# A change to a kernel

A Trainium2 kernel in Tile for eight cores. Each change is traced through the code before it is run; then its result is given, and at the end why.

## The inputs

From the reference program:

~~~python
D_MODEL = 1024
BATCH = 1
SEQ = 512
DEPTH = 1
GDN_HEADS = 4
GDN_HEAD_DIM = 128
GDN_WIDTH = GDN_HEADS * GDN_HEAD_DIM
CONV_WIDTH = 4
GDN_CHUNK = 64
DSA_HEADS = 4
DSA_HEAD_DIM = 128
DSA_WIDTH = DSA_HEADS * DSA_HEAD_DIM
Q_RANK = 256
KV_RANK = 256
IDX_HEADS = 16
IDX_DIM = 64
IDX_TOPK_MAX = 256
Q_BLOCK = 128
REL_BUCKETS = 32
REL_MAX_DIST = 1024
PEER_HEADS = 8
PEER_KEYS = 128
PEER_EXPERTS = PEER_KEYS * PEER_KEYS
PEER_KEY_DIM = 256
PEER_TOPK = 16
PEER_BLOCK = 128
MIX_WIDTH = GDN_WIDTH + DSA_WIDTH
IN_SPLIT_SIZES = (GDN_WIDTH, GDN_WIDTH, GDN_WIDTH, GDN_WIDTH, GDN_HEADS, GDN_HEADS,
                  Q_RANK, KV_RANK, IDX_DIM, IDX_HEADS)
IN_WIDTH = sum(IN_SPLIT_SIZES)
EPS = 1e-6
F32 = jnp.float32
kernel_name = "hybrid_gdn_dsa_peer_block"
~~~

## The kernel

This version passes the check below. Parts that the changes do not touch are left out, as marked.

~~~python
import math
import numpy as np
import ml_dtypes
import concourse.bass as bass
from contextlib import ExitStack
from concourse import mybir
F32 = mybir.dt.float32
BF16 = mybir.dt.bfloat16
U32 = mybir.dt.uint32
AF = mybir.ActivationFunctionType
OP = mybir.AluOpType
AX = mybir.AxisListType
RG = [list(range(8))]
NEG = -1.0e30
EPS = 1e-6
LNEXP = "natural_log_exp_and_others"
REGIONS = [(0, 1, 0, 16), (1, 1, 16, 8), (2, 2, 24, 5), (4, 4, 34, 3), (8, 8, 46, 1)]
NCAND = 54
# ... lines 19 to 21 left out
def _bf(a):
    return np.ascontiguousarray(np.asarray(a, np.float32).astype(ml_dtypes.bfloat16))
# ... lines 24 to 30 left out
def _const_tables():
    i = np.arange(128)
    r, c = i[:, None], i[None, :]
    ident = (r == c).astype(np.float32)
# ... lines 35 to 38 left out
    for L in (8, 16, 32, 64):
# ... lines 40 to 46 left out
    cf = {"identf": ident, "triu": (r <= c).astype(np.float32), "onesf": np.ones((128, 128))}
# ... lines 48 to 50 left out
    code = np.zeros(NCAND, np.uint32)
# ... lines 52 to 55 left out
    cu = np.concatenate([np.arange(128, dtype=np.uint32), code])
    cu = np.ascontiguousarray(np.broadcast_to(cu[None], (128, 128 + NCAND)))
# ... lines 58 to 62 left out
def _bucket_onehot():
# ... lines 64 to 74 left out
    return _bf(e)
def kernel(tc, ins, outs):
    nc = tc.nc
    V, S, G, T, Q = nc.vector, nc.scalar, nc.gpsimd, nc.tensor, nc.sync
    pid = nc.sync.partition_id()
    hd = nc.s_assert_within(pid >> 1, 0, 3)
    pidg = nc.gpsimd.partition_id()
    hdg = nc.s_assert_within(pidg >> 1, 0, 3)
    cbn, OB, cfn, OF, cun, cmn = _const_tables()
    cb_d = nc.inline_tensor(cbn, name="cst_b")
    cf_d = nc.inline_tensor(cfn, name="cst_f")
# ... lines 86 to 91 stand in the diff
        P0 = top.enter_context(tc.sbuf_pool(name="persist", bufs=1))
        PSG = top.enter_context(tc.psum_pool(name="psg", bufs=3))
        PSD = top.enter_context(tc.psum_pool(name="psd", bufs=3))
        PU = top.enter_context(tc.psum_pool(name="pu", bufs=2))
        def pg_(shape, dt=F32):
            return PSG.tile(shape, dt, name="psg", tag="psg")
        def pd_(shape, dt=F32):
            return PSD.tile(shape, dt, name="psd", tag="psd")
        def sb(pool, shape, dt, name):
            return pool.tile(shape, dt, name=name)
        cb = sb(P0, list(cbn.shape), BF16, "cb")
        cf = sb(P0, list(cfn.shape), F32, "cf")
        cu = sb(P0, list(cun.shape), U32, "cu")
        def CB(k):
            o, w = OB[k]
            return cb[:, o:o + w]
        def CF(k):
            o, w = OF[k]
            return cf[:, o:o + w]
# ... lines 111 to 114 left out
        S.preload_act_table_set(LNEXP)
        PE_ = top.enter_context(tc.sbuf_pool(name="early", bufs=1))
        wd = PE_.tile([128, 8, 600], BF16, name="wd", offset=0)
        wqi = PE_.tile([128, 2, 1024], BF16, name="wqi", offset=9600)
        wqd = PE_.tile([128, 2, 16, 2, 64], BF16, name="wqd", offset=13696)
        wg = PE_.tile([128, 8, 384], BF16, name="wg", offset=21888)
        hx = PE_.tile([128, 8, 8, 64], BF16, name="hx", offset=28032)
        wq = PE_.tile([128, 8, 2048], BF16, name="wq", offset=0)
        vexp = PE_.tile([128, 16, 1024], BF16, name="vexp", offset=0)
        kT = sb(P0, [128, 16, 128], BF16, "kT")
# ... lines 125 to 132 stand in the diff
        PRL = MS.enter_context(tc.sbuf_pool(name="stream", bufs=3))
        PD2 = MS.enter_context(tc.sbuf_pool(name="d2", bufs=8))
        PG1 = MS.enter_context(tc.sbuf_pool(name="g1", bufs=16))
        def m(shape, dt, name):
            return sb(PM, shape, dt, name)
        def d2(shape, dt, name):
# ... lines 139 to 208 stand in the diff
        r1b = m([128, 64], F32, "r1b")
        rsq(r1b[:], pr1[:], 1024.0)
# ... lines 211 to 286 stand in the diff
        cqT = m([128, 2, 64], F32, "cqT")
        for b in range(2):
            V.scalar_tensor_tensor(cqT[:, b, :], pcv2[:, b, :], gq[:, b:b + 1], crs[:, 0, :], OP.mult, OP.mult)
        cqh = m([128, 2, 64], BF16, "cqh")
# ... lines 291 to 311 stand in the diff
        V.memset(pvz[:, 0:3], 0.0)
        zr = d2([64, 512], F32, "zr")
        qT = m([128, 512], BF16, "qT")
# ... lines 315 to 320 stand in the diff
                T.matmul(pj[:].rearrange("p (r t) -> p r t", r=8), lhsT=wg[:, k, j * 128:(j + 1) * 128], rhs=hx[:, :, k, :], start=(k == 0), stop=(k == 7))
            return pj
        def conv(j, dst):
            pcv = pg_([128, 512])
            for i in range(4):
                T.matmul(pcv[:], lhsT=dg[:, j * 4 + i, :], rhs=pp[:, j, i:i + 512], start=(i == 0), stop=(i == 3))
# ... lines 327 to 347 stand in the diff
            V.tensor_scalar(xab[pr_, 4:8], gv[pr_, f, 1, :], -1.0, None, OP.mult)
        xm = m([128, 8], F32, "xm")
        V.tensor_scalar(xm[:], xab[:], 0.0, None, OP.max)
        xa = m([128, 8], F32, "xa")
        V.scalar_tensor_tensor(xa[:], xm[:], -2.0, xab[:], OP.mult, OP.add)
        S.activation(xa[:], xa[:], AF.Exp)
        S.activation(xa[:], xa[:], AF.Ln, bias=onec[:])
        sp = m([128, 8], F32, "sp")
# ... lines 356 to 361 stand in the diff
        gc = m([128, 8], F32, "gc")
        V.tensor_copy(gc[:], pgt[:])
        Gc, Gt, lnb = gc[:, 0:4], gc[:, 4:8], sp[:, 4:8]
        GN = m([128, 4], F32, "GN")
        V.tensor_scalar(GN[:], Gc, -1.0, None, OP.mult)
        GL = m([128, 4], F32, "GL")
# ... lines 368 to 376 stand in the diff
                T.matmul(pss[:, j * 4 + t:j * 4 + t + 1], lhsT=sq[:, j, t * 128:(t + 1) * 128], rhs=CB("ones")[:, 0:1], start=True, stop=True)
        lnr = m([128, 8], F32, "lnr")
        S.activation(lnr[:], pss[:], AF.Ln, bias=epsc[:])
        bs = m([128, 4], F32, "bs")
        FA = m([128, 4], F32, "FA")
        FQ = m([128, 4], F32, "FQ")
        V.scalar_tensor_tensor(FA[:], lnr[:, 4:8], -0.5, GL[:], OP.mult, OP.add)
        V.scalar_tensor_tensor(bs[:], lnr[:, 4:8], -0.5, GN[:], OP.mult, OP.add)
        V.scalar_tensor_tensor(FQ[:], lnr[:, 0:4], -0.5, GQ[:], OP.mult, OP.add)
# ... lines 386 to 405 left out
        I_ = CB("ident")
        def mm4(terms):
            p = pg_([128, 4, 128])
            for t in range(4):
                for n, (l, r) in enumerate(terms):
                    la = l[:, t, :] if l is not None else I_
                    ra = r[:, t, :] if r is not None else I_
                    T.matmul(p[:, t, :], lhsT=la, rhs=ra, start=(n == 0), stop=(n == len(terms) - 1))
            return p
        def ev(p, name, eng, scale=None):
            d = g1k([128, 4, 128], BF16, name)
            if eng is S:
                S.activation(d[:], p[:], AF.Copy, scale=(1.0 if scale is None else scale))
            elif scale is None:
                V.tensor_copy(d[:], p[:])
            else:
                V.tensor_scalar(d[:], p[:], scale, None, OP.mult)
            return d
# ... lines 424 to 426 left out
        X = g1k([128, 4, 128], BF16, "X")
# ... lines 428 to 431 left out
        Ao = {}
        for L in (8, 16, 32, 64):
# ... lines 434 to 446 left out
        Y = ev(mm4([(P1T, X4), (None, P1)]), "Y8", V)
# ... lines 448 to 463 left out
        pkn = pg_([128, 4, 128], BF16)
        for t in range(4):
            T.transpose(pkn[:, t, :], kTt[:, t * 128:(t + 1) * 128], I_)
        kbg = m([128, 4, 128], BF16, "kbg")
        ktl = m([128, 4, 128], BF16, "ktl")
        V.tensor_tensor(kbg[:], pkn[:], sc[:, 0:4].unsqueeze(2).to_broadcast([128, 4, 128]), OP.mult)
        V.tensor_tensor(ktl[:], pkn[:], sc[:, 4:8].unsqueeze(2).to_broadcast([128, 4, 128]), OP.mult)
        pvn = pg_([128, 4, 64], BF16)
        for t in range(4):
            T.transpose(pvn[:, t, :], vT[:, t * 128:(t + 1) * 128], CB("ident")[0:64, 0:64])
# ... lines 474 to 480 stand in the diff
            Y = Yn
        WTn = ev(mm4([(kbg, Y)]), "WTn", S, -1.0)
        osq = m([64, 512], BF16, "osq")
        a2i = m([64, 8, 128], BF16, "a2i")
        a2o = m([64, 8, 128], BF16, "a2o")
        Sf = None
        Sb = None
        for t in range(4):
            pvw = pg_([128, 64])
            T.matmul(pvw[:], lhsT=Y[:, t, :], rhs=vb[:, t, :], start=True, stop=(t == 0))
# ... lines 491 to 505 left out
            po = pg_([64, 128])
# ... lines 507 to 509 left out
            S.activation(osq[:, t * 128:(t + 1) * 128], po[:], AF.Square)
            V.tensor_tensor(a2i[:, 2 * t:2 * t + 2, 0:64], po[:].rearrange("p (a b) -> p a b", a=2), zg[:, t * 128:(t + 1) * 128].rearrange("p (a b) -> p a b", a=2), OP.mult)
            if t < 3:
                Sf, Sb = Sn, Sbn
# ... lines 514 to 520 stand in the diff
        a2v = a2o[:].rearrange("p (h f) c -> p h f c", f=2)
        oss = m([64, 4, 64], F32, "oss")
        V.tensor_tensor(oss[:], a2v[:, :, 0, 64:128], a2v[:, :, 1, 64:128], OP.add)
        rsq(oss[:], oss[:], 128.0)
# ... lines 525 to 543 stand in the diff
            lw = qst[:, 2 * hp:2 * hp + 2, :].rearrange("p a b -> p (a b)")
            T.matmul(pi[:], lhsT=lw, rhs=ago[:, :, 128:192], start=True, stop=False)
            T.matmul(pi[:], lhsT=lw, rhs=ago[:, :, 192:256], start=False, stop=True)
# ... lines 547 to 579 stand in the diff
            T.matmul(pf[:], lhsT=relb[:, :], rhs=eb[:, c2 * 512:(c2 + 1) * 512], start=True, stop=True)
            ft = PRL.tile([4, 512], BF16, name="ft", tag="pb")
            S.copy(ft[:], pf[:])
            Q.dma_start(out=ftab[:, c2 * 512:(c2 + 1) * 512], in_=ft[:])
        fap = ftab[:, :]
        for h in range(4):
            Q.dma_start(out=btile[(h % 2) * 64:(h % 2) * 64 + 64, h // 2, :], in_=bass.AP(fap.tensor, 448 + h * 1024 - pid * 64, [[1, 64], [1, 512]]))
        wkT = d2([128, 4, 2, 128], BF16, "wkT")
        pkt = pd_([128, 8, 128], BF16)
        for h in range(4):
# ... lines 590 to 597 stand in the diff
                T.matmul(pqh[:, h, :], lhsT=wqu[:, b, h * 128:(h + 1) * 128], rhs=cqh[:, b, :], start=(b == 0), stop=(b == 1))
        qh = m([128, 4, 64], BF16, "qh")
        S.activation(qh[:], pqh[:], AF.Copy, scale=128.0 ** -0.5)
        pqq = pd_([128, 2, 256])
# ... lines 602 to 604 left out
        qq = m([128, 2, 256], BF16, "qq")
        S.copy(qq[:], pqq[:])
        ckn = d2([128, 4, 256], BF16, "ckn")
        for b in range(2):
            pn = pd_([128, 4, 128], BF16)
# ... lines 610 to 629 stand in the diff
            ptp = pd_([128, 4, 128], BF16)
            for kb in range(4):
                T.transpose(ptp[:, kb, :], pb[:, kb * 128:(kb + 1) * 128], I_)
            S.copy(pTt[:, :, pr2 * 128:(pr2 + 1) * 128], ptp[:])
        ppc = pd_([128, 2, 256])
        for b in range(2):
# ... lines 636 to 653 stand in the diff
            for h in range(4):
                T.matmul(px2[:, db, :], lhsT=woB[:, h, db * 128:(db + 1) * 128], rhs=obT[:, h, :], start=(n == 0), stop=False)
                n += 1
            for h in range(4):
                T.matmul(px2[:, db, :], lhsT=woA[:, h, db * 128:(db + 1) * 128], rhs=oa[:, h, :], start=False, stop=(h == 3))
        V.tensor_tensor(x2T[:], px2[:], xoT[:], OP.add)
        sq2 = g1k([128, 8, 64], BF16, "sq2")
        S.activation(sq2[:], x2T[:], AF.Square)
        pn2 = pd_([128, 64])
        for db in range(8):
            T.matmul(pn2[:], lhsT=CB("ones"), rhs=sq2[:, db, :], start=(db == 0), stop=(db == 7))
        r2 = m([128, 64], F32, "r2")
        rsq(r2[:], pn2[:], 1024.0)
        x2g = d2([128, 8, 64], F32, "x2g")
# ... lines 668 to 699 stand in the diff
            for j in range(8):
                hs = hf * 8 + j
# ... lines 702 to 709 stand in the diff
            ps2 = pd_([128, 2, 128])
            for h4 in range(4):
                h = hh * 4 + h4
                for sd in range(2):
                    T.matmul(ps2[h4 * 32:(h4 + 1) * 32, sd, :], lhsT=qy[:, 2 * h + sd, p2 * 32:(p2 + 1) * 32], rhs=kT[:, sd * 8 + h, :], start=True, stop=True, tile_position=(0, h4 * 32))
            spk = PR.tile([128, 2, 128], F32, name="spk")
            V.scalar_tensor_tensor(spk[:].bitcast(U32), ps2[:].bitcast(U32), 0xFFFFFF80, cu[:, 0:128].unsqueeze(1).to_broadcast([128, 2, 128]), OP.bitwise_and, OP.bitwise_or)
# ... lines 717 to 758 left out
        for p2 in range(2):
# ... lines 760 to 766 left out
            for p1 in range(2):
# ... lines 768 to 775 left out
                for t4 in range(4):
# ... lines 777 to 780 left out
                    S.copy(gsrc[:, :, t4 * 4:t4 * 4 + 4].rearrange("j c t -> j t c"), pg[:])
                p = p2 * 2 + p1
                gdst = sb(PP, [128, 8, 256], BF16, "gdst%d" % p)
                with tc.collective(replica_groups=RG, shared_outs=[gdst[:]], sems=1) as cc:
                    (rs_,) = cc.sems
                    cc.remote_dma_broadcast_einops(gdst[:], gsrc[:].rearrange("j (c i) t -> j c (i t)", c=8), remote_sem=rs_, rearrange="R p S f -> S p R f")
                    cc.wait_inc(rs_, 16, acquire=[gdst[:]])
                Gd.append(gdst)
        for e in range(16):
            pa = PU.tile([128, 8, 64], F32, name="pu")
# ... lines 791 to 797 stand in the diff
            a_ = act[:].rearrange("j i (r q) -> j i r q", r=8)[:, :, :, p * 16:(p + 1) * 16]
            g_ = Gd[p][:].rearrange("j r (i t) -> j i r t", t=16)
            for i in range(16):
                V.tensor_tensor(ag[:, i], a_[:, i], g_[:, i], OP.mult)
            ysrc = PR.tile([128, 8, 8, 16], BF16, name="ysrc")
            for hf in range(2):
                py = pg_([128, 4, 128])
                for d in range(4):
                    db = hf * 4 + d
# ... lines 807 to 813 left out
            with tc.collective(replica_groups=RG, shared_outs=[yd[:]], sems=1) as cc:
                (rs_,) = cc.sems
                cc.remote_dma_broadcast_einops(yd[:], ysrc[:].rearrange("p s d t -> p s (d t)"), remote_sem=rs_, rearrange="R p S f -> S p R f")
                cc.wait_inc(rs_, 16, acquire=[yd[:]])
# ... lines 818 to 839 left out
            with tc.collective(replica_groups=RG, shared_outs=[odst[:]], sems=1) as cc:
                (rs_,) = cc.sems
                cc.remote_dma_broadcast_einops(odst[:], osrc[:], remote_sem=rs_, repeat="R p f -> S p R f")
                cc.wait_inc(rs_, 16, acquire=[odst[:]])
            Q.dma_start(out=out_v[p], in_=odst[:])
~~~

## The check

Each version is built for the chip and then run in the instruction-level simulator with its race detector on. The run must end, and the outputs must be finite and agree with the reference within bounds. A version can fail by a data race, a semaphore race, a deadlock, NaN or inf, wrong values, a read of memory that it has not written, or a refusal by the build. The simulator fills memory that was never written with NaN and refuses most reads of bytes that still belong to an earlier tile. Tile gives a tile its slot at its first write; tiles of one tag take their slots in the order in which the code first writes them, while other ready work may be reordered; a deadlock over slots is found when the kernel is built.

## Change 1, to the kernel above

~~~diff
--- before.py
+++ after.py
@@ -86,6 +86,7 @@
     cu_d = nc.inline_tensor(cun, name="cst_u")
     cm_d = nc.inline_tensor(cmn, name="cst_causal")
     eb_d = nc.inline_tensor(_bucket_onehot(), name="cst_bucket")
+    oh_d = nc.inline_tensor(_bf(np.broadcast_to(np.eye(4).reshape(1, 16), (128, 16))), name="cst_onehot")
     ftab = nc.dram_tensor("ftab", [4, 1024], BF16)
     top = ExitStack()
     with top:
@@ -125,8 +126,10 @@
         UT = sb(P0, [128, 8, 2048], BF16, "UT")
         h2T = sb(P0, [128, 8, 64], BF16, "h2T")
         x2T = sb(P0, [128, 8, 64], F32, "x2T")
-        vTa = sb(P0, [128, 14], F32, "vTa")
-        vTb = sb(P0, [128, 29], F32, "vTb")
+        vTa = sb(P0, [128, 8], F32, "vTa")
+        vTc = sb(P0, [128, 6], F32, "vTc")
+        vTb = sb(P0, [128, 13], F32, "vTb")
+        vTd = sb(P0, [128, 16], F32, "vTd")
         MS = ExitStack()
         PM = MS.enter_context(tc.sbuf_pool(name="mixer", bufs=1))
         PUN = MS.enter_context(tc.sbuf_pool(name="ustage", bufs=4))
@@ -139,70 +142,93 @@
             return PD2.tile(shape, dt, name=name, tag="d2")
         def g1k(shape, dt, name):
             return PG1.tile(shape, dt, name=name, tag="g1")
+        SYNC = mybir.DependencyInfo(mybir.DependencyClass.Sync, mybir.DependencyReason.DATA)
+        bulk = []
+        def after(ins, prior):
+            tc.add_manual_dep(ins.ins, prior.ins.name, SYNC, reason="paced load")
+            return ins
+        def bulk_load(out, in_, depth=3):
+            d = Q.dma_start(out=out, in_=in_)
+            if len(bulk) >= depth:
+                after(d, bulk[-depth])
+            bulk.append(d)
+            return d
         x2d = ins["x"][0]
         w_in = ins["w_in"][0].rearrange("(k p) c -> p k c", p=128)
+        cw = ins["conv_w"][0]
         xo = d2([64, 1024], BF16, "xo")
-        vra = m([14, 128], BF16, "vra")
-        vrb = m([29, 128], BF16, "vrb")
+        vrl = m([8, 128], BF16, "vrl")
+        vra = m([6, 128], BF16, "vra")
+        vrb = m([13, 128], BF16, "vrb")
+        vrd = m([16, 128], BF16, "vrd")
+        alr = m([128, 2], BF16, "alr")
+        relb = m([33, 4], BF16, "relb")
+        etile = sb(P0, [128, 16], F32, "etile")
         V.memset(vrb[:], 0.0)
+        V.memset(relb[:], NEG)
+        V.memset(etile[:], math.e)
         Q.dma_start(out=xo[:], in_=x2d[bass.ds(pid * 64, 64), :])
         S.dma_start(out=cb[:], in_=cb_d[:, :])
-        S.dma_start(out=vra[0:8, :], in_=ins["ln1_g"][0].rearrange("(k p) -> k p", p=128))
-        Q.dma_start(out=wd[:], in_=w_in[:, :, 2048:2648])
-        Q.dma_start(out=cf[:], in_=cf_d[:, :])
-        G.dma_start(out=vra[8:10, :], in_=ins["q_norm_g"][0].rearrange("(k p) -> k p", p=128))
-        G.dma_start(out=vra[10:12, :], in_=ins["kv_norm_g"][0].rearrange("(k p) -> k p", p=128))
-        for j in range(2):
-            G.dma_start(out=vra[12:13, 64 * j:64 * j + 64], in_=ins["idx_ln_g"][0:1, :])
-            G.dma_start(out=vra[13:14, 64 * j:64 * j + 64], in_=ins["idx_ln_b"][0:1, :])
-        wg2 = w_in[:, :, 0:1024].rearrange("p k (g c) -> p k g c", g=2)
-        for g in range(2):
-            Q.dma_start(out=wg[:, :, g * 128:(g + 1) * 128], in_=w_in[:, :, bass.ds(hd * 128 + g * 512, 128)])
-        Q.dma_start(out=wg[:, :, 256:320], in_=w_in[:, :, bass.ds(pid * 64 + 1536, 64)])
-        Q.dma_start(out=wg[:, :, 320:384], in_=w_in[:, :, bass.ds(pid * 64 + 1024, 64)])
-        cw = ins["conv_w"][0]
+        S.dma_start(out=vrl[:], in_=ins["ln1_g"][0].rearrange("(k p) -> k p", p=128))
+        S.dma_start(out=vra[0:2, :], in_=ins["q_norm_g"][0].rearrange("(k p) -> k p", p=128))
+        S.dma_start(out=vra[2:4, :], in_=ins["kv_norm_g"][0].rearrange("(k p) -> k p", p=128))
+        for row, nm in ((4, "idx_ln_g"), (5, "idx_ln_b")):
+            S.dma_start(out=vra[row:row + 1, :].rearrange("o (j d) -> o j d", j=2), in_=ins[nm][0:1, :].unsqueeze(1).to_broadcast([1, 2, 64]))
+        Q.dma_start(out=wd[:, 0:4, :], in_=w_in[:, 0:4, 2048:2648])
+        Q.dma_start(out=wd[:, 4:8, :], in_=w_in[:, 4:8, 2048:2648])
         G.dma_start(out=vrb[0:4, :], in_=cw[:, bass.ds(hdg * 128, 128)])
         G.dma_start(out=vrb[4:8, :], in_=cw[:, bass.ds(hdg * 128 + 512, 128)])
         G.dma_start(out=vrb[8:12, 64:128], in_=cw[:, bass.ds(pidg * 64 + 1024, 64)])
         G.dma_start(out=vrb[12:13, 0:64], in_=ins["gdn_norm_g"][0:1, bass.ds((pidg & 1) * 64, 64)])
-        G.dma_start(out=vrb[13:21, :], in_=ins["ln2_g"][0].rearrange("(k p) -> k p", p=128))
-        G.dma_start(out=vrb[21:29, :], in_=ins["final_g"].rearrange("(k p) -> k p", p=128))
-        alr = m([128, 2], BF16, "alr")
         G.dma_start(out=alr[:, 0:1], in_=bass.AP(ins["a_log"][:, :].tensor, hdg + 0, [[0, 128], [1, 1]]))
         G.dma_start(out=alr[:, 1:2], in_=bass.AP(ins["dt_bias"][:, :].tensor, hdg + 0, [[0, 128], [1, 1]]))
-        Q.dma_start(out=wqi[:], in_=ins["w_qidx_up"][0].rearrange("(k p) c -> p k c", p=128))
-        relb = m([33, 4], BF16, "relb")
-        V.memset(relb[:], NEG)
-        G.dma_start(out=relb[0:32, :], in_=ins["rel_bias"][:, :])
+        Q.dma_start(out=cf[:], in_=cf_d[:, :])
+        for g in (1, 0):
+            Q.dma_start(out=wg[:, :, g * 128:(g + 1) * 128], in_=w_in[:, :, bass.ds(hd * 128 + g * 512, 128)])
         eb = d2([33, 1024], BF16, "eb")
-        Q.dma_start(out=eb[:], in_=eb_d[:, :])
         wqu = m([128, 2, 512], BF16, "wqu")
         wkv = m([128, 2, 1024], BF16, "wkv")
-        Q.dma_start(out=wqu[:], in_=ins["w_q_up"][0].rearrange("(k p) c -> p k c", p=128))
-        Q.dma_start(out=wkv[:], in_=ins["w_kv_up"][0].rearrange("(k p) c -> p k c", p=128))
         cmask = m([128, 256], F32, "cmask")
-        for j in range(2):
-            Q.dma_start(out=cmask[j * 64:j * 64 + 64, :], in_=cm_d[:, bass.ds(448 + j * 256 - pid * 64, 256)])
+        ohr = m([128, 4], BF16, "ohr")
         knat = []
-        for nm in ("peer_sub_keys_1", "peer_sub_keys_2"):
-            kn = PUN.tile([128, 8, 128], BF16, name="kn", tag="un")
-            Q.dma_start(out=kn[:], in_=ins[nm][0].rearrange("h k d -> k h d"))
-            knat.append(kn)
-        Q.dma_start(out=cu[:], in_=cu_d[:, :])
+        def loads2(prior):
+            after(Q.dma_start(out=wqi[:, 0], in_=ins["w_qidx_up"][0, 0:128, :]), prior)
+            Q.dma_start(out=wqi[:, 1], in_=ins["w_qidx_up"][0, 128:256, :])
+            Q.dma_start(out=ohr[:], in_=oh_d[:, bass.ds(hd * 4, 4)])
+            Q.dma_start(out=wg[:, :, 256:320], in_=w_in[:, :, bass.ds(pid * 64 + 1536, 64)])
+            Q.dma_start(out=wg[:, :, 320:384], in_=w_in[:, :, bass.ds(pid * 64 + 1024, 64)])
+        def loads3(prior):
+            bulk.append(after(Q.dma_start(out=wqu[:], in_=ins["w_q_up"][0].rearrange("(k p) c -> p k c", p=128)), prior))
+            Q.dma_start(out=relb[0:32, :], in_=ins["rel_bias"][:, :])
+            Q.dma_start(out=vrd[0:8, :], in_=ins["ln2_g"][0].rearrange("(k p) -> k p", p=128))
+            Q.dma_start(out=vrd[8:16, :], in_=ins["final_g"].rearrange("(k p) -> k p", p=128))
+            for j in range(2):
+                Q.dma_start(out=cmask[j * 64:j * 64 + 64, :], in_=cm_d[:, bass.ds(448 + j * 256 - pid * 64, 256)])
+            bulk_load(eb[:], eb_d[:, :])
+            for k in range(2):
+                bulk_load(wkv[:, k], ins["w_kv_up"][0, k * 128:(k + 1) * 128, :])
+            for nm in ("peer_sub_keys_1", "peer_sub_keys_2"):
+                kn = PUN.tile([128, 8, 128], BF16, name="kn", tag="un")
+                for f in range(2):
+                    bulk_load(kn[:, f * 4:f * 4 + 4, :], ins[nm][0, f * 4:f * 4 + 4].rearrange("h k d -> k h d"))
+                knat.append(kn)
+            bulk_load(cu[:], cu_d[:, :])
         def rsq(out, in_, n):
             p = out.shape[0]
             S.activation(out, in_, AF.Ln, scale=1.0 / n, bias=epsc[0:p, :])
             S.activation(out, out, AF.Exp, scale=-0.5)
+        man = ExitStack()
+        man.enter_context(tc.manual_schedule(engines={mybir.EngineType.PE, mybir.EngineType.Activation, mybir.EngineType.DVE, mybir.EngineType.SP}))
         xoT = m([128, 8, 64], BF16, "xoT")
         pxo = pd_([128, 8, 64], BF16)
         for k in range(8):
             T.transpose(pxo[:, k, :], xo[:, k * 128:(k + 1) * 128], CB("ident")[0:64, 0:64])
+        pvl = pg_([128, 8], BF16)
+        T.transpose(pvl[:, :], vrl[:, :], CB("ident")[0:8, 0:8])
         sqx = g1k([128, 8, 64], BF16, "sqx")
         S.activation(sqx[:], pxo[:], AF.Square)
-        pva = pg_([128, 14], BF16)
-        T.transpose(pva[:, :], vra[:, :], CB("ident")[0:14, 0:14])
-        V.tensor_copy(vTa[:], pva[:])
-        g1, gq, gkv, gig, gib = vTa[:, 0:8], vTa[:, 8:10], vTa[:, 10:12], vTa[:, 12:13], vTa[:, 13:14]
+        V.tensor_copy(vTa[:, 0:8], pvl[:])
+        g1, gq, gkv, gig, gib = vTa[:, 0:8], vTc[:, 0:2], vTc[:, 2:4], vTc[:, 4:5], vTc[:, 5:6]
         pr1 = pd_([128, 64])
         for k in range(8):
             T.matmul(pr1[:], lhsT=CB("ones"), rhs=sqx[:, k, :], start=(k == 0), stop=(k == 7))
@@ -211,76 +237,91 @@
         xog = d2([128, 8, 64], F32, "xog")
         V.tensor_tensor(xog[:], pxo[:], g1.unsqueeze(2).to_broadcast([128, 8, 64]), OP.mult)
         S.copy(xoT[:], pxo[:])
-        hf_ = d2([128, 8, 64], F32, "hf")
-        V.tensor_tensor(hf_[:], xog[:], r1b[:].unsqueeze(1).to_broadcast([128, 8, 64]), OP.mult)
         hhi = m([128, 8, 64], BF16, "hhi")
         hlo = m([128, 8, 64], BF16, "hlo")
-        V.tensor_copy(hhi[:], hf_[:])
-        with tc.collective(replica_groups=RG, shared_outs=[hx[:]], sems=1) as cc:
+        r1v = r1b[:].unsqueeze(1).to_broadcast([128, 8, 64])
+        hin = V.tensor_tensor(hhi[:], xog[:], r1v, OP.mult)
+        with tc.collective(replica_groups=RG, shared_outs=[hx[:]], sems=1, stream="c1") as cc:
             (rs_,) = cc.sems
             cc.remote_dma_broadcast_einops(hx[:].rearrange("p r k t -> p r (k t)"), hhi[:].rearrange("p k t -> p (k t)"), remote_sem=rs_, repeat="R p f -> S p R f")
             cc.wait_inc(rs_, 16, acquire=[hx[:]])
+        loads2(hin)
+        hf_ = d2([128, 8, 64], F32, "hf")
+        V.tensor_tensor(hf_[:], xog[:], r1v, OP.mult)
         V.tensor_tensor(hlo[:], hf_[:], hhi[:], OP.subtract)
+        pva = pg_([128, 6], BF16)
+        T.transpose(pva[:, :], vra[:, :], CB("ident")[0:6, 0:6])
+        V.tensor_copy(vTc[:], pva[:])
+        pvb = pg_([128, 13], BF16)
+        T.transpose(pvb[:, :], vrb[:, :], CB("ident")[0:13, 0:13])
+        V.tensor_copy(vTb[:, 0:13], pvb[:])
+        cvT, ggd, g2, gf = vTb[:, 0:12], vTb[0:64, 12:13], vTd[:, 0:8], vTd[:, 8:16]
+        dg = m([128, 12, 128], BF16, "dg")
+        for j in (4, 5, 6, 7, 0, 1, 2, 3, 8, 9, 10, 11):
+            G.tensor_scalar(dg[:, j, :], CB("ident"), cvT[:, j:j + 1], None, OP.mult)
         pkx = pd_([64, 64])
-        pwn = pd_([64, 24])
+        pwn = pg_([64, 24])
         pcv2 = pd_([128, 4, 64])
         for k in range(8):
-            for jj, xx in enumerate((hhi, hlo)):
-                T.matmul(pkx[:], lhsT=wd[:, k, 520:584], rhs=xx[:, k, :], start=(k == 0 and jj == 0), stop=(k == 7 and jj == 1))
+            T.matmul(pwn[:, 16:24], lhsT=hhi[:, k, :], rhs=wd[:, k, 0:8], start=(k == 0), stop=(k == 7))
         for b in range(2):
             for k in range(8):
                 T.matmul(pcv2[:, 2 + b, :], lhsT=wd[:, k, 264 + b * 128:392 + b * 128], rhs=hhi[:, k, :], start=(k == 0), stop=(k == 7))
-        for k in range(8):
-            for jj, xx in enumerate((hhi, hlo)):
-                T.matmul(pwn[:, 0:16], lhsT=xx[:, k, :], rhs=wd[:, k, 584:600], start=(k == 0 and jj == 0), stop=(k == 7 and jj == 1))
-        for k in range(8):
-            T.matmul(pwn[:, 16:24], lhsT=hhi[:, k, :], rhs=wd[:, k, 0:8], start=(k == 0), stop=(k == 7))
-        for b in range(2):
+        n = 0
+        for xx in (hhi, hlo):
             for k in range(8):
-                for jj, xx in enumerate((hhi, hlo)):
-                    T.matmul(pcv2[:, b, :], lhsT=wd[:, k, 8 + b * 128:136 + b * 128], rhs=xx[:, k, :], start=(k == 0 and jj == 0), stop=(k == 7 and jj == 1))
+                T.matmul(pkx[:], lhsT=wd[:, k, 520:584], rhs=xx[:, k, :], start=(n == 0), stop=(n == 15))
+                n += 1
         kx = m([64, 64], F32, "kx")
         V.tensor_copy(kx[:], pkx[:])
+        n = 0
+        for xx in (hhi, hlo):
+            for k in range(8):
+                T.matmul(pwn[:, 0:16], lhsT=xx[:, k, :], rhs=wd[:, k, 584:600], start=(n == 0), stop=(n == 15))
+                n += 1
         pxc = pg_([128, 2, 64])
         T.matmul(pxc[:, 0, :], lhsT=CF("cen")[0:64, :], rhs=kx[:], start=True, stop=True)
         ksq = m([128, 64], F32, "ksq")
         S.activation(ksq[:], pxc[:, 0, :], AF.Square)
+        csq = g1k([128, 4, 64], BF16, "csq")
+        S.activation(csq[:, 2:4], pcv2[:, 2:4], AF.Square)
         T.matmul(pxc[:, 1, :], lhsT=CF("onesf"), rhs=ksq[:], start=True, stop=True)
-        krs = m([128, 64], F32, "krs")
-        rsq(krs[:], pxc[:, 1, :], 128.0)
-        kxf = m([128, 64], F32, "kxf")
-        V.tensor_tensor(kxf[:], pxc[:, 0, :], krs[:], OP.mult)
-        V.tensor_scalar(kxf[:], kxf[:], gig, gib, OP.mult, OP.add)
-        agi = m([128, 256], BF16, "agi")
-        ago = m([128, 8, 256], BF16, "ago")
-        V.tensor_copy(agi[:, 128:192], kxf[:])
-        V.tensor_tensor(agi[:, 192:256], kxf[:], agi[:, 128:192], OP.subtract)
-        csq = g1k([128, 4, 64], BF16, "csq")
-        S.activation(csq[:], pcv2[:], AF.Square)
         pcr = pg_([128, 2, 64])
-        for j in range(2):
-            for b in range(2):
-                T.matmul(pcr[:, j, :], lhsT=CB("ones"), rhs=csq[:, 2 * j + b, :], start=(b == 0), stop=(b == 1))
-        crs = m([128, 2, 64], F32, "crs")
-        rsq(crs[:], pcr[:], 256.0)
-        for b in range(2):
-            V.scalar_tensor_tensor(agi[:, b * 64:b * 64 + 64], pcv2[:, 2 + b, :], gkv[:, b:b + 1], crs[:, 1, :], OP.mult, OP.mult)
-        with tc.collective(replica_groups=RG, shared_outs=[ago[:]], sems=1) as cc:
-            (rs_,) = cc.sems
-            cc.remote_dma_broadcast_einops(ago[:], agi[:], remote_sem=rs_, repeat="R p f -> S p R f")
-            cc.wait_inc(rs_, 16, acquire=[ago[:]])
+        for b in range(2):
+            T.matmul(pcr[:, 1, :], lhsT=CB("ones"), rhs=csq[:, 2 + b, :], start=(b == 0), stop=(b == 1))
         wdx = m([64, 24], F32, "wdx")
         V.tensor_copy(wdx[:], pwn[:])
         pwd = pg_([128, 24])
         T.matmul(pwd[:], lhsT=CF("dup")[0:64, :], rhs=wdx[:], start=True, stop=True)
-        gsi = m([128, 4, 2, 2], F32, "gsi")
-        gso = m([128, 8, 2], F32, "gso")
-        for f in range(2):
-            V.tensor_copy(gsi[:, :, f, :], pwd[:, 16:24].rearrange("p (c h) -> p h c", c=2))
-        with tc.collective(replica_groups=RG, shared_outs=[gso[:]], sems=1) as cc:
+        krs = m([128, 64], F32, "krs")
+        rsq(krs[:], pxc[:, 1, :], 128.0)
+        crs = m([128, 2, 64], F32, "crs")
+        rsq(crs[:, 1, :], pcr[:, 1, :], 256.0)
+        agi = m([128, 272], BF16, "agi")
+        ago = m([128, 8, 272], BF16, "ago")
+        V.tensor_copy(agi[:, 256:272].bitcast(F32), pwd[:, 16:24])
+        kxf = m([128, 64], F32, "kxf")
+        V.tensor_tensor(kxf[:], pxc[:, 0, :], krs[:], OP.mult)
+        V.tensor_scalar(kxf[:], kxf[:], gig, gib, OP.mult, OP.add)
+        for b in range(2):
+            V.scalar_tensor_tensor(agi[:, b * 64:b * 64 + 64], pcv2[:, 2 + b, :], gkv[:, b:b + 1], crs[:, 1, :], OP.mult, OP.mult)
+        V.tensor_copy(agi[:, 128:192], kxf[:])
+        agd = V.tensor_tensor(agi[:, 192:256], kxf[:], agi[:, 128:192], OP.subtract)
+        with tc.collective(replica_groups=RG, shared_outs=[ago[:]], sems=1, stream="c2") as cc:
             (rs_,) = cc.sems
-            cc.remote_dma_broadcast_einops(gso[:], gsi[:].rearrange("p h f c -> p (h f) c"), remote_sem=rs_, rearrange="R p S f -> S p R f")
-            cc.wait_inc(rs_, 16, acquire=[gso[:]])
+            cc.remote_dma_broadcast_einops(ago[:], agi[:], remote_sem=rs_, repeat="R p f -> S p R f")
+            cc.wait_inc(rs_, 16, acquire=[ago[:]])
+        loads3(agd)
+        for b in range(2):
+            n = 0
+            for xx in (hhi, hlo):
+                for k in range(8):
+                    T.matmul(pcv2[:, b, :], lhsT=wd[:, k, 8 + b * 128:136 + b * 128], rhs=xx[:, k, :], start=(n == 0), stop=(n == 15))
+                    n += 1
+        S.activation(csq[:, 0:2], pcv2[:, 0:2], AF.Square)
+        for b in range(2):
+            T.matmul(pcr[:, 0, :], lhsT=CB("ones"), rhs=csq[:, b, :], start=(b == 0), stop=(b == 1))
+        rsq(crs[:, 0, :], pcr[:, 0, :], 256.0)
         wrow = m([128, 8], F32, "wrow")
         for j in range(2):
             V.tensor_scalar(wrow[64 * j:64 * j + 64, :], pwd[64 * j:64 * j + 64, 0:16].rearrange("p (a b) -> p a b", b=2)[:, :, j], 1.0 / 32, None, OP.mult)
@@ -291,21 +332,11 @@
         cql = m([128, 2, 64], BF16, "cql")
         V.tensor_copy(cqh[:], cqT[:])
         V.tensor_tensor(cql[:], cqT[:], cqh[:], OP.subtract)
-        for b in range(2):
-            for j in range(2):
-                G.tensor_copy(wqd[:, b, :, j, :], wqi[:, b, :].rearrange("p (h d) -> p h d", d=64))
-        pvb = pg_([128, 29], BF16)
-        T.transpose(pvb[:, :], vrb[:, :], CB("ident")[0:29, 0:29])
-        V.tensor_copy(vTb[:], pvb[:])
-        cvT, ggd, g2, gf = vTb[:, 0:12], vTb[0:64, 12:13], vTb[:, 13:21], vTb[:, 21:29]
-        dg = m([128, 12, 128], BF16, "dg")
-        for j in range(12):
-            G.tensor_scalar(dg[:, j, :], CB("ident"), cvT[:, j:j + 1], None, OP.mult)
         al = m([128, 2], F32, "al")
-        V.tensor_copy(al[:], alr[:])
+        G.tensor_copy(al[:], alr[:])
         nea = m([128, 1], F32, "nea")
-        S.activation(nea[:], al[:, 0:1], AF.Exp)
-        V.tensor_scalar(nea[:], nea[:], -1.0, None, OP.mult)
+        G.tensor_tensor(nea[:], etile[:, 0:1], al[:, 0:1], OP.pow)
+        G.tensor_scalar(nea[:], nea[:], -1.0, None, OP.mult)
         pp = m([128, 2, 515], BF16, "pp")
         pvz = m([128, 515], BF16, "pvz")
         V.memset(pp[:, :, 0:3], 0.0)
@@ -315,6 +346,10 @@
         kTt = m([128, 512], BF16, "kTt")
         vT = m([64, 512], BF16, "vT")
         zg = m([64, 512], F32, "zg")
+        sq = m([128, 2, 512], BF16, "sq")
+        for b in range(2):
+            for j in range(2):
+                G.tensor_copy(wqd[:, b, :, j, :], wqi[:, b, :].rearrange("p (h d) -> p h d", d=64))
         def proj(j):
             pj = pg_([128, 512])
             for k in range(8):
@@ -327,21 +362,12 @@
             S.activation(dst[:], pcv[:], AF.Silu)
         pk_ = proj(1)
         V.tensor_copy(pp[:, 1, 3:515], pk_[:])
-        pq_ = proj(0)
-        S.copy(pp[:, 0, 3:515], pq_[:])
-        conv(1, kTt)
-        conv(0, qT)
-        pz_ = proj(2)
-        V.tensor_copy(pvz[64:128, 3:515], pz_[64:128, :])
-        S.activation(zr[:], pz_[0:64, :], AF.Silu)
-        pcv = pg_([64, 512])
-        for i in range(4):
-            T.matmul(pcv[:], lhsT=dg[64:128, 8 + i, 64:128], rhs=pvz[64:128, i:i + 512], start=(i == 0), stop=(i == 3))
-        S.activation(vT[:], pcv[:], AF.Silu)
-        S.preload_act_table_set(LNEXP)
-        G.tensor_scalar(zg[:], zr[:], ggd, None, OP.mult)
+        gso = m([128, 2, 8, 4], F32, "gso")
+        gsr = m([128, 2, 8], F32, "gsr")
+        V.tensor_tensor(gso[:], ago[:, :, 256:272].bitcast(F32).rearrange("p r (c h) -> p c r h", c=2), ohr[:].unsqueeze(1).unsqueeze(1).to_broadcast([128, 2, 8, 4]), OP.mult)
+        V.reduce_sum(gsr[:], gso[:], axis=AX.X)
         xab = m([128, 8], F32, "xab")
-        gv = gso[:].rearrange("p (t f) c -> p f c t", f=2)
+        gv = gsr[:].rearrange("p c (t f) -> p f c t", f=2)
         for f in range(2):
             pr_ = slice(f * 64, f * 64 + 64)
             V.tensor_scalar(xab[pr_, 0:4], gv[pr_, f, 0, :], al[pr_, 1:2], None, OP.add)
@@ -356,6 +382,11 @@
         V.tensor_tensor(sp[:], xm[:], xa[:], OP.add)
         gt = m([128, 4], F32, "gt")
         V.tensor_scalar(gt[:], sp[:, 0:4], nea[:], None, OP.mult)
+        pq_ = proj(0)
+        S.copy(pp[:, 0, 3:515], pq_[:])
+        pz_ = proj(2)
+        S.activation(zr[:], pz_[0:64, :], AF.Silu)
+        V.tensor_copy(pvz[64:128, 3:515], pz_[64:128, :])
         pgt = pg_([128, 8])
         T.matmul(pgt[:, 0:4], lhsT=CF("triu"), rhs=gt[:], start=True, stop=True)
         T.matmul(pgt[:, 4:8], lhsT=CF("onesf"), rhs=gt[:], start=True, stop=True)
@@ -368,9 +399,30 @@
         V.tensor_tensor(GL[:], Gc, lnb, OP.subtract)
         GQ = m([128, 4], F32, "GQ")
         V.tensor_scalar(GQ[:], Gc, math.log(128.0 ** -0.5), None, OP.add)
-        sq = m([128, 2, 512], BF16, "sq")
+        conv(1, kTt)
         V.tensor_tensor(sq[:, 1, :], kTt[:], kTt[:], OP.mult)
+        conv(0, qT)
         V.tensor_tensor(sq[:, 0, :], qT[:], qT[:], OP.mult)
+        pcv = pg_([64, 512])
+        for i in range(4):
+            last_conv = T.matmul(pcv[:], lhsT=dg[64:128, 8 + i, 64:128], rhs=pvz[64:128, i:i + 512], start=(i == 0), stop=(i == 3))
+        S.activation(vT[:], pcv[:], AF.Silu)
+        S.preload_act_table_set(LNEXP)
+        qst = d2([128, 16, 64], BF16, "qst")
+        for hf in range(2):
+            pq = pd_([128, 8, 64])
+            for hh in range(8):
+                h = hf * 8 + hh
+                n = 0
+                for b in range(2):
+                    lw = wqd[:, b, h].rearrange("p j d -> p (j d)")
+                    for xx in (cqh, cql):
+                        T.matmul(pq[:, hh, :], lhsT=lw, rhs=xx[:, b, :], start=(n == 0), stop=(n == 3))
+                        n += 1
+            S.copy(qst[:, hf * 8:hf * 8 + 8, :], pq[:])
+            V.tensor_tensor(qst[64:128, hf * 8:hf * 8 + 8, :], pq[64:128], qst[64:128, hf * 8:hf * 8 + 8, :], OP.subtract)
+        man.close()
+        G.tensor_scalar(zg[:], zr[:], ggd, None, OP.mult)
         pss = pg_([128, 8])
         for j in (1, 0):
             for t in range(4):
@@ -474,7 +526,7 @@
         vb = m([128, 4, 64], BF16, "vb")
         V.tensor_tensor(vb[:], pvn[:], sc[:, 8:12].unsqueeze(2).to_broadcast([128, 4, 64]), OP.mult)
         for L in (8, 16, 32, 64):
-            NP = ev(mm4([(Ao[L], Y)]), "NP%d" % L, V, -1.0)
+            NP = ev(mm4([(Ao[L], Y)]), "NP%d" % L, S, -1.0)
             Yn = ev(mm4([(YT, NP), (None, Y)]), "Y%d" % (2 * L), V)
             if L < 64:
                 YT = ev(mm4([(NP, YT), (None, YT)]), "YT%d" % (2 * L), S)
@@ -514,7 +566,7 @@
         pos = pg_([64, 512])
         T.matmul(pos[:], lhsT=CB("ones")[0:64, 0:64], rhs=osq[:], start=True, stop=True)
         S.copy(a2i[:, :, 64:128], pos[:].rearrange("p (a b) -> p a b", a=8))
-        with tc.collective(replica_groups=RG, shared_outs=[a2o[:]], sems=1) as cc:
+        with tc.collective(replica_groups=RG, shared_outs=[a2o[:]], sems=1, stream="c3") as cc:
             (rs_,) = cc.sems
             cc.remote_dma_broadcast_einops(a2o[:], a2i[:], remote_sem=rs_, rearrange="R p S f -> S p R f")
             cc.wait_inc(rs_, 16, acquire=[a2o[:]])
@@ -525,19 +577,6 @@
         oa = m([128, 4, 64], BF16, "oa")
         for f in range(2):
             V.tensor_tensor(oa[f * 64:(f + 1) * 64], a2v[:, :, f, 0:64], oss[:], OP.mult)
-        qst = d2([128, 16, 64], BF16, "qst")
-        for hf in range(2):
-            pq = pd_([128, 8, 64])
-            for hh in range(8):
-                h = hf * 8 + hh
-                n = 0
-                for b in range(2):
-                    lw = wqd[:, b, h].rearrange("p j d -> p (j d)")
-                    for xx in (cqh, cql):
-                        T.matmul(pq[:, hh, :], lhsT=lw, rhs=xx[:, b, :], start=(n == 0), stop=(n == 3))
-                        n += 1
-            S.copy(qst[:, hf * 8:hf * 8 + 8, :], pq[:])
-            V.tensor_tensor(qst[64:128, hf * 8:hf * 8 + 8, :], pq[64:128], qst[64:128, hf * 8:hf * 8 + 8, :], OP.subtract)
         acc = d2([128, 512], F32, "acc")
         for hp in range(8):
             pi = pd_([128, 8, 64])
@@ -547,33 +586,18 @@
             rl = PRL.tile([128, 512], F32, name="rl", tag="rl")
             S.activation(rl[:], pi[:].rearrange("p a b -> p (a b)"), AF.Relu)
             if hp == 0:
-                V.tensor_scalar(acc[:], rl[:], wrow[:, 0:1], None, OP.mult)
+                V.tensor_scalar(acc[:], rl[:], wrow[:, hp:hp + 1], None, OP.mult)
             else:
                 V.scalar_tensor_tensor(acc[:], rl[:], wrow[:, hp:hp + 1], acc[:], OP.mult, OP.add)
         psc = pd_([128, 512])
         T.matmul(psc[:], lhsT=CF("dup"), rhs=acc[:], start=True, stop=True)
         scr = d2([128, 512], F32, "scr")
-        S.copy(scr[:], psc[:])
         st = m([128, 256], F32, "st")
         V.tensor_tensor(st[0:64], psc[0:64, 0:256], cmask[0:64], OP.add)
         V.tensor_tensor(st[64:128], psc[64:128, 256:512], cmask[64:128], OP.add)
-        top8 = m([128, 128], F32, "top8")
-        for r in range(16):
-            V.max(out=top8[:, r * 8:r * 8 + 8], in_=st[:])
-            if r < 15:
-                V.match_replace(out=st[:], in_to_replace=top8[:, r * 8:r * 8 + 8], in_values=st[:], imm_value=-3.0e38)
-        pt = pd_([64, 128])
-        T.matmul(pt[:], lhsT=CF("shift"), rhs=top8[:], start=True, stop=True)
-        mrg = m([64, 128], F32, "mrg")
-        V.tensor_tensor(mrg[:], top8[0:64, :], pt[:, ::-1], OP.max)
-        thr = m([64, 1], F32, "thr")
-        V.tensor_reduce(thr[:], mrg[:], axis=AX.X, op=OP.min)
-        pth = pd_([128, 1])
-        T.matmul(pth[:], lhsT=CF("dup")[0:64, :], rhs=thr[:], start=True, stop=True)
-        thd = m([128, 1], F32, "thd")
-        V.tensor_copy(thd[:], pth[:])
-        mb = d2([128, 512], F32, "mb")
-        V.tensor_scalar(mb[:], scr[:], thd[:], NEG, OP.is_lt, OP.mult)
+        S.copy(scr[:], psc[:])
+        ckT = d2([128, 2, 8, 64], BF16, "ckT")
+        S.copy(ckT[:].rearrange("p b r t -> p r b t"), ago[:, :, 0:128].rearrange("p r (b t) -> p r b t", b=2))
         btile = m([128, 2, 512], BF16, "btile")
         for c2 in range(2):
             pf = pd_([4, 512])
@@ -590,8 +614,6 @@
             for b in range(2):
                 T.transpose(pkt[:, h * 2 + b, :], wkv[:, b, h * 256:h * 256 + 128], I_)
         S.copy(wkT[:].rearrange("p h b c -> p (h b) c"), pkt[:])
-        ckT = d2([128, 2, 8, 64], BF16, "ckT")
-        G.tensor_copy(ckT[:].rearrange("p b r t -> p r b t"), ago[:, :, 0:128].rearrange("p r (b t) -> p r b t", b=2))
         pqh = pd_([128, 4, 64])
         for h in range(4):
             for b in range(2):
@@ -610,20 +632,42 @@
             for kb in range(4):
                 T.transpose(pn[:, kb, :], ckT[:, b, 2 * kb:2 * kb + 2, :].rearrange("p r t -> p (r t)"), I_)
             S.copy(ckn[:, :, b * 128:(b + 1) * 128], pn[:])
+        pl2 = []
+        for pr2 in range(2):
+            pl_ = pd_([128, 8, 64])
+            for b in range(2):
+                T.matmul(pl_[:], lhsT=qq[:, b, pr2 * 128:(pr2 + 1) * 128], rhs=ckT[:, b], start=(b == 0), stop=False)
+            T.matmul(pl_[:].rearrange("p a b -> p (a b)"), lhsT=CB("rev"), rhs=btile[:, pr2, :], start=False, stop=True)
+            pl2.append(pl_)
+        top8 = m([128, 128], F32, "top8")
+        for r in range(16):
+            V.max(out=top8[:, r * 8:r * 8 + 8], in_=st[:])
+            if r < 15:
+                V.match_replace(out=st[:], in_to_replace=top8[:, r * 8:r * 8 + 8], in_values=st[:], imm_value=-3.0e38)
+        pt = pd_([128, 129])
+        thr_mm = T.matmul(pt[0:64, 0:128], lhsT=CF("shift"), rhs=top8[:], start=True, stop=True)
+        mrg = m([64, 128], F32, "mrg")
+        V.tensor_tensor(mrg[:], top8[0:64, :], pt[0:64, 127::-1], OP.max)
+        thr = m([64, 1], F32, "thr")
+        V.tensor_reduce(thr[:], mrg[:], axis=AX.X, op=OP.min)
+        T.matmul(pt[:, 128:129], lhsT=CF("dup")[0:64, :], rhs=thr[:], start=True, stop=True)
+        thd = m([128, 1], F32, "thd")
+        V.tensor_copy(thd[:], pt[:, 128:129])
+        mb = d2([128, 512], F32, "mb")
+        V.tensor_scalar(mb[:], scr[:], thd[:], NEG, OP.is_lt, OP.mult)
         pTt = d2([128, 4, 256], BF16, "pTt")
+        lgs, mxs = [], []
         for pr2 in range(2):
-            pl2 = pd_([128, 8, 64])
-            for b in range(2):
-                T.matmul(pl2[:], lhsT=qq[:, b, pr2 * 128:(pr2 + 1) * 128], rhs=ckT[:, b], start=(b == 0), stop=False)
-            T.matmul(pl2[:].rearrange("p a b -> p (a b)"), lhsT=CB("rev"), rhs=btile[:, pr2, :], start=False, stop=True)
             lg = PRL.tile([128, 512], F32, name="lg", tag="rl")
-            V.tensor_tensor(lg[:], pl2[:].rearrange("p a b -> p (a b)"), mb[:], OP.add)
+            V.tensor_tensor(lg[:], pl2[pr2][:].rearrange("p a b -> p (a b)"), mb[:], OP.add)
             mx = PRL.tile([128, 1], F32, name="mx")
-            V.reduce_max(mx[:], lg[:], axis=AX.X)
-            V.tensor_scalar(mx[:], mx[:], -1.0, None, OP.mult)
+            V.tensor_reduce(mx[:], lg[:], axis=AX.X, op=OP.max, negate=True)
+            lgs.append(lg)
+            mxs.append(mx)
+        for pr2 in range(2):
             pe = PRL.tile([128, 512], F32, name="pe", tag="rl")
             sm = PRL.tile([128, 1], F32, name="sm")
-            S.activation(pe[:], lg[:], AF.Exp, bias=mx[:], accum_out=sm[:])
+            S.activation(pe[:], lgs[pr2][:], AF.Exp, bias=mxs[pr2][:], accum_out=sm[:])
             V.reciprocal(sm[:], sm[:])
             pb = PRL.tile([128, 512], BF16, name="pb", tag="pb")
             V.tensor_scalar(pb[:], pe[:], sm[:], None, OP.mult)
@@ -636,18 +680,23 @@
             for kb in range(4):
                 T.matmul(ppc[:, b, :], lhsT=ckn[:, kb, b * 128:(b + 1) * 128], rhs=pTt[:, kb, :], start=(kb == 0), stop=(kb == 3))
         pcs = m([128, 2, 256], BF16, "pcs")
-        S.copy(pcs[:], ppc[:])
+        S.copy(pcs[:, 0], ppc[:, 0])
+        V.tensor_copy(pcs[:, 1], ppc[:, 1])
         pob = pd_([128, 4, 64])
         for h in range(4):
             for b in range(2):
                 T.matmul(pob[:, h, :], lhsT=wkv[:, b, h * 256 + 128:h * 256 + 256], rhs=pcs[:, b, h * 64:(h + 1) * 64], start=(b == 0), stop=(b == 1))
         obT = m([128, 4, 64], BF16, "obT")
         S.copy(obT[:], pob[:])
+        pvd = pd_([128, 16], BF16)
+        T.transpose(pvd[:, :], vrd[:, :], CB("ident")[0:16, 0:16])
+        V.tensor_copy(vTd[:], pvd[:])
         woA = m([128, 4, 1024], BF16, "woA")
         woB = m([128, 4, 1024], BF16, "woB")
         w_out = ins["w_out"][0]
-        Q.dma_start(out=woB[:], in_=w_out[512:1024].rearrange("(r p) d -> p r d", p=128))
-        Q.dma_start(out=woA[:], in_=w_out[0:512].rearrange("(r p) d -> p r d", p=128))
+        for w, o in ((woB, 512), (woA, 0)):
+            for k in range(4):
+                bulk_load(w[:, k], w_out[o + k * 128:o + (k + 1) * 128])
         px2 = pd_([128, 8, 64])
         for db in range(8):
             n = 0
@@ -668,32 +717,38 @@
         V.tensor_tensor(x2g[:], x2T[:], g2.unsqueeze(2).to_broadcast([128, 8, 64]), OP.mult)
         V.tensor_tensor(h2T[:], x2g[:], r2[:].unsqueeze(1).to_broadcast([128, 8, 64]), OP.mult)
         Wqd = ins["peer_w_query"][0].rearrange("(k p) c -> p k c", p=128)
-        for hf in range(2):
-            pk2 = PU.tile([128, 8, 128], BF16, name="pu")
-            for j in range(8):
-                T.transpose(pk2[:, j, :], knat[hf][:, j, :], I_)
-            S.copy(kT[:, hf * 8:hf * 8 + 8, :], pk2[:])
-        for e in range(16):
+        def u_block(e):
             un = PUN.tile([128, 1024], BF16, name="un", tag="un")
-            Q.dma_start(out=un[:], in_=ins["peer_u"][0, e * 128:(e + 1) * 128, :])
+            bulk_load(un[:], ins["peer_u"][0, e * 128:(e + 1) * 128, :])
             pu = PU.tile([128, 8, 128], BF16, name="pu")
             for k in range(8):
                 T.transpose(pu[:, k, :], un[:, k * 128:(k + 1) * 128], I_)
-            (S.copy if e % 2 else V.tensor_copy)(UT[:, :, e * 128:(e + 1) * 128], pu[:])
+            S.copy(UT[:, 0:4, e * 128:(e + 1) * 128], pu[:, 0:4])
+            V.tensor_copy(UT[:, 4:8, e * 128:(e + 1) * 128], pu[:, 4:8])
+        with tc.issue_after(last_conv.ins):
+            for hf in range(2):
+                pk2 = PU.tile([128, 8, 128], BF16, name="pu")
+                for j in range(8):
+                    T.transpose(pk2[:, j, :], knat[hf][:, j, :], I_)
+                S.copy(kT[:, hf * 8:hf * 8 + 8, :], pk2[:])
+            for e in range(4):
+                u_block(e)
         for k in range(8):
-            Q.dma_start(out=wq[:, k, :], in_=Wqd[:, k, :])
+            for f in range(2):
+                bulk_load(wq[:, k, f * 1024:(f + 1) * 1024], Wqd[:, k, f * 1024:(f + 1) * 1024])
+        with tc.issue_after(thr_mm.ins):
+            for e in range(4, 16):
+                u_block(e)
         MS.close()
         PP = top.enter_context(tc.sbuf_pool(name="peer", bufs=1, reuse_waits="tile"))
         PR = top.enter_context(tc.sbuf_pool(name="rot", bufs=2, reuse_waits="tile"))
         hall = sb(PP, [128, 8, 512], BF16, "hall")
-        with tc.collective(replica_groups=RG, shared_outs=[hall[:]], sems=1) as cc:
+        with tc.collective(replica_groups=RG, shared_outs=[hall[:]], sems=1, stream="c1") as cc:
             (rs_,) = cc.sems
             cc.remote_dma_broadcast_einops(hall[:], h2T[:].rearrange("p k t -> p (k t)"), remote_sem=rs_, repeat="R p f -> S p R f")
             cc.wait_inc(rs_, 16, acquire=[hall[:]])
         iotaE = sb(PP, [128, 128, 16], BF16, "iotaE")
         G.tensor_copy(iotaE[:], CB("iota").unsqueeze(2).to_broadcast([128, 128, 16]))
-        etile = sb(PP, [128, 16], F32, "etile")
-        V.memset(etile[:], math.e)
         qy = sb(PP, [128, 16, 64], BF16, "qy")
         for hf in range(2):
             pq = pd_([128, 8, 64])
@@ -702,8 +757,8 @@
                 for k in range(8):
                     T.matmul(pq[:, j, :], lhsT=wq[:, k, hs * 128:(hs + 1) * 128], rhs=h2T[:, k, :], start=(k == 0), stop=(k == 7))
             S.copy(qy[:, hf * 8:hf * 8 + 8, :], pq[:])
-        for e in range(4):
-            Q.dma_start(out=vexp[:, e * 4:(e + 1) * 4, :], in_=ins["peer_v"][0, e * 512:(e + 1) * 512, :].rearrange("(t p) d -> p t d", p=128))
+        for e in range(16):
+            bulk_load(vexp[:, e, :], ins["peer_v"][0, e * 128:(e + 1) * 128, :])
         act = sb(PP, [128, 16, 512], BF16, "act")
         Gd = []
         def route(p2, hh):
@@ -791,7 +846,7 @@
             for k in range(8):
                 T.matmul(pa[:], lhsT=UT[:, k, e * 128:(e + 1) * 128], rhs=hall[:, :, k * 64:(k + 1) * 64], start=(k == 0), stop=(k == 7))
             S.activation(act[:, e, :], pa[:].rearrange("p a b -> p (a b)"), AF.Gelu)
-        S.preload_act_table_set(LNEXP)
+        tc.keep_in_program_order(S.preload_act_table_set(LNEXP))
         out_v = outs[0][0].rearrange("(r q t) d -> q t r d", r=8, t=16)
         for p in range(4):
             ag = PR.tile([128, 16, 8, 16], BF16, name="ag", tag="g4", bufs=3)
~~~

### Trace

1. Hunks in order.
- `oh_d`: a [128,16] bf16 DRAM constant holding four one-hot rows.
- `vTa`/`vTb` split into `vTa` [8], `vTc` [6], `vTb` [13], `vTd` [16].
- Load block: `after`, `bulk_load`, `loads2`, `loads3`; the vector rows are split into `vrl`, `vra`, `vrb`, `vrd`; `etile` moves to P0; `manual_schedule` opens for PE, ACT, DVE and SP.
- Front end: `hhi` formed directly; matmul groups in `pwn`, `pkx`, `pcv2`, `pxc`, `pcr` reordered; the gate exchange is merged into `agi`/`ago` [.., 272]; streams `c1`, `c2` named.
- `nea` moves to GpSimd; `gso`, `gsr`, `ohr` do the head selection; `pq_`, `pz_`, the convolutions and `qst` move; the manual region closes after `qst`.
- `NP` evacuation goes to ScalarE; `a2o` is on stream `c3`.
- DSA: `scr`, `ckT`, `pl2`, `pt`, top-8, softmax reordered; `pcs` split; `pvd` added; `woA`/`woB` paced.
- `u_block`, `wq`, `vexp` paced; `hall` on `c1`; the last preload pinned.

2. Vector rows: does any transpose read an unwritten row? `vrl` gets 8 rows. `vra` gets 0:2, 2:4, 4 and 5, and the two single rows write both 64-column halves through the repeated source. `vrb` is memset, then partly loaded. `vrd` gets 0:8 and 8:16. Each identity slice matches its row count (8, 6, 13, 16). `pvb` has 13 bf16 columns, an odd count. The Trainium skill's PSUM page says an odd last slot zeroes the half-word after it; that half-word is column 13, outside the 13-column tile, and nothing reads it. The new indices agree with the contents: `gq` 0:2, `gkv` 2:4, `gig` 4, `gib` 5, `g2` 0:8, `gf` 8:16. `vTd` is written from `pvd` before `x2g` reads `g2`.

3. `hhi` and `hlo`. Formerly f32 `hf_` was copied to bf16; now the same f32 product is rounded at `hhi`, and `hf_` is computed again for the subtraction. The values are the same.

4. Matmul groups sharing a bank. `pcv2` is 4×64×4 = 1024 bytes. Blocks 2 and 3 finish before blocks 0 and 1 start, one group at a time. A later `start` clears bits, not data, so block 2 remains readable. `pwn` closes 16:24 before opening 0:16. `pxc[:, 1]` starts after `pxc[:, 0]` is complete, and `kxf` still reads intact data. `pcr[:, 1]` then `pcr[:, 0]` likewise. No group is open beside another.

5. psg slots under program order: `pvl` 0, `pva` 1, `pvb` 2, `pwn` 0 after the `vTa` copy, `pxc` 1 after `vTc`, `pcr` 2 after the `vTb` copy, `pwd` 0. `pwd` needs `pwn` free, and `V.tensor_copy(wdx[:], pwn[:])` comes earlier. `pk_` takes `pxc`'s slot after `kxf`. `pwd` and `pcr` are last read at `wrow` and `rsq(crs[:, 0, :]...)`, both before `proj(0)`. `pq_`, `pz_`, `pgt` and the convolutions follow with their readers in code order.
psd: `pxo`, `pr1`, `pcv2`, then `pkx` in the slot of `pr1`. The two `pq` tiles find the slots of `pxo` and `pkx` free. No cycle.

6. Cross-engine waits in the manual region. DVE order is `hin`, `hlo`, `vTc`, `vTb`, `kx`, `wdx`, the `agi` parts. ACT does `ksq`, `csq[2:4]`, `krs`, `crs[1]`. PE issues `pxc[0]`, `pxc[1]`, `pcr[1]`, `pwd`. Each wait points to an earlier line: `kxf` needs `krs`, which needs `pxc[1]`, which needs `ksq`. SP stops at `loads2` until `hin` and at `loads3` until `agd`; `hin` needs `xo`, `cb`, `vrl`, and `agd` needs `wd` and `cf`, all issued before those stops. No cycle.

7. Gate exchange. `agi[:, 256:272].bitcast(F32)` starts at byte 512 and holds 8 f32 values, as does `pwd[:, 16:24]`. Row length 272 bf16 is 544 bytes, 136 f32, so the strided bitcast of `ago` is aligned. Column c*4+h becomes `gso[p, c, r, h]`; `ohr` is row `hd` of the 4×4 identity because `ds(hd * 4, 4)` picks it. The sum over h leaves `gsr[p, c, r]`, the value formerly received as `gso[p, r, c]`. The view `(t f)` gives r = 2t+f as before. Reduction is in f32.
Could f32 halves in a bf16 buffer look like NaN? Low halves can carry that pattern, but every compute reader uses either 0:256 as bf16 or 256:272 as f32; only the byte-moving exchange sees them as bf16. No arithmetic touches them in that dtype. The suspicion closes only if the simulator does not test DMA payloads, which stays a residual risk.

8. GpSimd work. `al`, `nea`, `etile` are all SBUF, so the no-PSUM rule holds. e**a equals the former Exp; `etile` is memset early in P0, under the name its later readers use. ACT order now has Exp and Ln before the first Silu, then the preload, then copies.

9. DSA slots. `pl2` holds two psd banks and `pt` takes the third. `thd` comes from `pt` and is its last read, which frees that bank for the first `ptp`; then come `mb` and `lg0`. So the three suffice. `pt` column 128 is started after DVE has read `pt[0:64, 127::-1]`, since `thr` feeds that matmul. The slice gives columns 127 down to 0, as the old full reversal of 128 did.
Tag `rl`: `lg0`, `lg1`, `pe0`; `pe1` waits for `lg0`, which `pe0`'s activation reads last. Closed.
Tag `d2` with 8 slots: `xo`, `xog`, `hf`, `eb`, `zr`, `qst`, `acc`, `scr`; `ckT`, `wkT`, `ckn` follow the first three, `mb` can follow `eb` (last read by `pf`), and `pTt` can follow `zr`. All live ranges allow it.

10. Shared banks between ACT and DVE. `pu[:, 0:4]` and `pu[:, 4:8]` lie in one 2048-byte bank, as do the halves of `ppc`. A simultaneous read would be a collision by the Trainium skill's PSUM page. Tile serializes two engines on one bank of a tensor, so these become waits.

11. Paced loads. The chain is `wqu`, `eb`, `wkv`×2, keys×4, `cu`, `woB`/`woA`×8, `un0`–`un3`, `wq`×16, `un4`–`un15`, `vexp`×16, each waiting on the third before. `un0`, `un1` use the two unused slots of four; `un2`, `un3` wait on the key transposes, held only behind `last_conv`. `wq` covers bytes 0–32767 of the early pool and so waits for `wd`, `wqi`, `wqd`, `wg`, `hx`; their last readers are in the manual region. `un4` waits on `wq` loads and `un0`, and its transposes follow `thr_mm`, which needs neither. `vexp` waits for `qy`, which needs `wq` and `h2T`, not `vexp`. No cycle.
The new slices are the same rows: `vexp[:, e]` is rows e*128 on, as e*4+t was; `w_out` 512+k*128 fits `woB`.

12. Space: `ago` adds 256 bytes, `agi` 32, `gso` about 192, the new vector rows about 512, and small tiles less; about 1 KiB in all. The full total cannot be formed from the printed lines, and the growth is small.

13. Weighing. No fault was met. The riskiest new access is the f32 data inside bf16 `agi`/`ago`; it is closed by `ago[:, :, 256:272].bitcast(F32)`, the only computing reader. Next is the three-bank hold of `pl2` with `pt`, closed by the `thd` copy, the last read of `pt`. What remains is builder behaviour over the new scheduling calls. The forecast is a pass.

Verdict before the run: it passes the check (chance of passing: 73 in 100).

### Result

The version produced NaN or inf.

~~~text
concourse.bass_interp.WorkerFailure: Worker process crashed during simulation: 8 (exit code 1)
Worker 8 raised bass_rust.NonfiniteError: agi_347 has 6 nan elements, 0.017233455882352942%
~~~

## Why change 1 failed

Another version passed the same check. Against the failing version:

~~~diff
--- before.py
+++ after.py
@@ -299,7 +299,8 @@
         rsq(crs[:, 1, :], pcr[:, 1, :], 256.0)
         agi = m([128, 272], BF16, "agi")
         ago = m([128, 8, 272], BF16, "ago")
-        V.tensor_copy(agi[:, 256:272].bitcast(F32), pwd[:, 16:24])
+        V.tensor_copy(agi[:, 256:264], pwd[:, 16:24])
+        V.tensor_tensor(agi[:, 264:272], pwd[:, 16:24], agi[:, 256:264], OP.subtract)
         kxf = m([128, 64], F32, "kxf")
         V.tensor_tensor(kxf[:], pxc[:, 0, :], krs[:], OP.mult)
         V.tensor_scalar(kxf[:], kxf[:], gig, gib, OP.mult, OP.add)
@@ -364,7 +365,9 @@
         V.tensor_copy(pp[:, 1, 3:515], pk_[:])
         gso = m([128, 2, 8, 4], F32, "gso")
         gsr = m([128, 2, 8], F32, "gsr")
-        V.tensor_tensor(gso[:], ago[:, :, 256:272].bitcast(F32).rearrange("p r (c h) -> p c r h", c=2), ohr[:].unsqueeze(1).unsqueeze(1).to_broadcast([128, 2, 8, 4]), OP.mult)
+        gsf = m([128, 8, 8], F32, "gsf")
+        V.tensor_tensor(gsf[:], ago[:, :, 256:264], ago[:, :, 264:272], OP.add)
+        V.tensor_tensor(gso[:], gsf[:].rearrange("p r (c h) -> p c r h", c=2), ohr[:].unsqueeze(1).unsqueeze(1).to_broadcast([128, 2, 8, 4]), OP.mult)
         V.reduce_sum(gsr[:], gso[:], axis=AX.X)
         xab = m([128, 8], F32, "xab")
         gv = gsr[:].rearrange("p c (t f) -> p f c t", f=2)
~~~

The simulator judges what an instruction or a DMA reads in the dtype of the view through which it is read; the broadcast reads `agi[:]` with no bitcast, so as bf16. It reported "agi_347 has 6 nan elements", and `agi` is `m([128, 272], BF16, "agi")`. The share fits: 128 × 272 = 34816, and 6/34816 = 0.01723%.

The cause is `V.tensor_copy(agi[:, 256:272].bitcast(F32), pwd[:, 16:24])`. It puts eight f32 values per partition into sixteen bf16 cells. A low half holds arbitrary mantissa bits; when the eight bits in its exponent place are all ones and its fraction is not zero, it reads as a bf16 NaN. That happens about once in 256, so the 1024 low halves give about 4 on average; 6 fits. Finite gate values are enough. The message names no instruction; likely it is the broadcast's read of `agi[:]`.

The passing kernel kept these values in `gsi`, declared F32, with a collective of its own. The repair writes a bf16 head to 256:264 and the bf16 remainder to 264:272, and sums them into `gsf`. Every cell is then a finite bf16 number, at slightly lower precision: a cure of the encoding.

On a chip only the checker objects: the broadcast copies bf16 to bf16, and the sole computing reader, `ago[:, :, 256:272].bitcast(F32)`, recovers the f32 bits.

The trace in hindsight. Step 7 went wrong. It asked the right question, "Could f32 halves in a bf16 buffer look like NaN?", and answered that low halves can carry the pattern. It then let the matter close "only if the simulator does not test DMA payloads", a condition it never established. Step 13 dropped that condition and called the access "closed by" the bitcast reader, which shows only that a chip gets the right bits.

The printed check fails a version for "NaN or inf", not only in outputs. The declaration of `agi` as BF16 and `cc.remote_dma_broadcast_einops(ago[:], agi[:], ...)` show the bits handled as bf16. Counting 128 × 8 low halves at about 1 in 256 would have made a NaN pattern likely on each core, so 73 was too high.

The other steps, recounted, show no error that bears on this result; the passing version keeps the slot, bank and pacing changes they examined.

To carry over. When f32 values are packed by bitcast into a bf16 tile that a broadcast reads as bf16, count how many low halves could read as NaN. This simulator can reject the tile even though the bits are copied intact.
